# A change to a kernel

A Trainium2 kernel in raw Bass. Each change is traced through the code before it is run; then its result is given, and at the end why.

## The inputs

From the reference program:

~~~python
D_MODEL = 1024
BATCH = 1
SEQ = 256
DEPTH = 2
N_MIXERS = 2
GRID_W = 64
Q_BLOCK = 128
EPS = 1e-6
A_HEAD_DIM = 64
A_N_HEADS = D_MODEL // (2 * A_HEAD_DIM)
A_ROT = A_HEAD_DIM // 4
ROPE_THETA_1D = 500000.0
B_HEAD_DIM = 128
B_N_HEADS = D_MODEL // B_HEAD_DIM
B_N_KV = max(1, B_N_HEADS // 4)
B_GROUP = B_N_HEADS // B_N_KV
ROPE_THETA_AXIAL = 10000.0
D_FF = -(-8 * D_MODEL // (3 * 256)) * 256
N_A_LAYERS = (DEPTH + 1) // 2
N_B_LAYERS = DEPTH // 2
DEPTH_2 = 1
GMLP_WIDTH = 768
GMLP_GROUPS = 4
GMLP_GROUP_DIM = GMLP_WIDTH // GMLP_GROUPS
GMLP_CHUNK = 128
HEAD_DIM = 64
HEADS_PER_GROUP = 4
DILATED_GROUPS = ((128, 1), (512, 4), (2048, 16))
N_ATTN_GROUPS = 3
N_ATTN_HEADS = N_ATTN_GROUPS * HEADS_PER_GROUP
ATTN_WIDTH = N_ATTN_HEADS * HEAD_DIM
ATTN_OUT_WIDTH = HEADS_PER_GROUP * HEAD_DIM
ATTN_BLOCK = 128
ROPE_THETA = 500000.0
ROT_DIM = HEAD_DIM // 4
N_BRANCHES = 2
IN_WIDTH = 2 * GMLP_WIDTH + 3 * ATTN_WIDTH + N_BRANCHES * D_MODEL
D_FF_2 = 2816
def setup_inputs(seed=0):
    out = dict(first_inputs(seed))
    for name, value in second_inputs(seed + 1).items():
        if name != "x":
            out[name + "_2"] = value
    return out
def setup_inputs(seed=0):
    import zlib
    import numpy as np
    out = dict(_drawn_inputs(seed))
    spreads = {}
    factors = {'ada_b': 2.785,
     'norm1_g': 8.0,
     'norm2_g': 5.829,
     'a_lam_q1': 3.585,
     'a_lam_k1': 8.0,
     'a_lam_q2': 8.0,
     'a_subln_g': 8.0,
     'b_qnorm_g': 8.0,
     'b_knorm_g': 8.0,
     'mix_norm_g_2': 4.736,
     'gmlp_norm_g_2': 8.0,
     'ffn_norm_g_2': 10.926,
     'conv_b_2': 31.464,
     'final_norm_g_2': 8.064}
    for name, (base, spread) in spreads.items():
        noise = np.random.default_rng([zlib.crc32(name.encode()), seed]).standard_normal(out[name].shape)
        drawn = base * np.exp(spread * noise) if base else spread * noise
        out[name] = __import__('jax').numpy.asarray(drawn.astype(out[name].dtype))
    for name, factor in factors.items():
        out[name] = (out[name] * factor).astype(out[name].dtype)
    return out
~~~

## The kernel

This version passes the check below. Parts that the changes do not touch are left out, as marked.

~~~python
import math
from contextlib import ExitStack
import numpy as np
import concourse.bass as bass
from concourse import mybir
F32 = mybir.dt.float32
F32R = mybir.dt.float32r
I32 = mybir.dt.int32
ALU = mybir.AluOpType
ACT = mybir.ActivationFunctionType
AX = mybir.AxisListType
P = 128
# ... lines 13 to 23 left out
VECS = 11
W2_COLS = 5888
LAM_INIT = 0.8 - 0.6 * math.exp(-0.3 * 0)
TWO_PI = 2 * math.pi
ROUND = 1.5 * 2.0 ** 23
QKV_A, WO_A, IN_0, OUT_0, QKV_B, WO_B, IN_1, OUT_1 = 0, 24, 32, 76, 98, 110, 118, 162
IN_C, TAIL_C, BR_A, BR_B, OUT_C, UP_C, DOWN_C, END = 184, 228, 230, 236, 238, 246, 290, 312
RAW = 4
SPL = 6
LOOP = 8
TILES_A = [(c, u) for u0 in (0, 2) for c in range(3) for u in (u0, u0 + 1)] + [(c, u) for c in range(3, 6) for u in range(4)]
BANKS_A = (0, 1, 2, 1, 0, 1)
CHUNK_DONE_A = {7: 0, 9: 1, 11: 2, 15: 3, 19: 4, 23: 5}
BANKS_FREE_A = {12: 2, 20: 4}
ADA_SLOTS = 4
EARLY = 10
VECTORS = 12
def fold_table():
    after = dict(zip(range(16, 36), (8, 9, 10, 11, 12, 14, 15, 16, 18, 19, 20, 22, 23, 24, 26, 27, 28, 28, 29, 29)))
    after.update({36: 31, 37: 31, 38: 31, 39: 31})
    for a0, q0 in ((40, 39), (48, 52), (56, 65), (64, 78)):
        after.update({a0 + n: q0 + n * 4 // 3 for n in range(8)})
    after.update(dict(zip(range(72, 80), (88, 89, 91, 92, 93, 94, 96, 97))))
    after.update(dict(zip(range(80, 88), (98, 99, 104, 105, 114, 115, 116, 117))))
    after.update({88 + n: 130 + 3 * n for n in range(8)})
    return after
FOLD_AFTER = fold_table()
LOAD_BEFORE = {**FOLD_AFTER, 33: 29, 34: 30, 35: 31, 36: 32, 37: 32, 38: 33, 39: 33}
# ... lines 52 to 57 stand in the diff
LEAD, LEAD_EV, AHEAD = 3, 2, 2
SCORE_BANKS_A = (0, 4, 0, 2, 0, 2, 0, 2)
PAIR_BANKS_A = (5, 5, 4, 5)
PV_BANKS_A = (5, 6, 7, 5, 6, 7, 6, 7)
CHUNKS_B = (2, 0, 1)
K_STEP_B, K_SCALE_STEP_B = 3, 5
SKEW = 4
def pieces(o):
    return ((0, 4), (4, 8)) if o == 4 else ((0, 2), (2, 4), (4, 6), (6, 8))
def pieces_done(o, t, p):
    first = sum(2 * len(pieces(n)) for n in range(o))
    return first + (p * T + t + 1 if o == 4 else t * len(pieces(o)) + p + 1)
OLD = {0: 0, 1: 1, 4: 2}
TURNED = {0: 0, 1: 1}
HALF = D // 2
SPATIAL_STEP, QK_STEPS = 26, (28, 29, 30)
Y_STEP, ATT_STEP = 31, 48
SCORE_STEPS, PROBT_STEPS, PV_STEPS = (33, 40), (36, 38, 43, 45), (37, 39, 44, 46)
MASK_STEPS, EXP_STEPS = (33, 34, 40, 41), (34, 36, 41, 43)
def c_bank(c):
    return c % 2 if c < 8 else 0
def first_steps(steps, n):
    return {step: index for step, index in steps.items() if index < n}
def at(const, turn=None, per=0):
    return const if turn is None else const + turn * per
def cols(start, turn, per, size):
    first = start if turn is None else start + turn * per
    return slice(first, first + size)
def program(nc, x_in, c_in, ada_w, ada_b, norm1_g, norm2_g, a_w_qkv, a_w_o, lq1, lk1, lq2, lk2,
            subln_g, b_w_qkv, b_w_o, qnorm_g, knorm_g, f_w_in, f_w_out, final_g, positions,
            mix_g, w_in_c, gmlp_g, w_spatial, b_spatial, w_branch_a, w_branch_b, w_out_c, ffn_g_c,
            w_up_c, conv_w, conv_b, w_down_c, final_g_c, rope_a, rope_b, inv_freq, masks, out):
    ctx = ExitStack()
    with ctx:
        def sem(name):
            return ctx.enter_context(nc.semaphore(name))
        def sb(name, shape, dt=F32):
            return ctx.enter_context(nc.sbuf_tensor(name, shape, dt))
        raw = sb("raw", [P, RAW, 2, CH])
        ada = sb("ada", [P, ADA_SLOTS, 2, CH])
        w_hi = sb("w_hi", [P, SPL, 2, CH], F32R)
        w_lo = sb("w_lo", [P, SPL, 2, CH], F32R)
        h_hi = sb("h_hi", [P, KD, S], F32R)
        h_lo = sb("h_lo", [P, KD, S], F32R)
        x = sb("x", [P, T, D])
        ident = sb("ident", [P, P])
        ones = sb("ones", [P, P])
        vecs = sb("vecs", [P, 237])
        cond = sb("cond", [P, KD])
        half = sb("half", [P, 20])
        mod = sb("mod", [P, 8 * VECTORS])
        gains = sb("gains", [P, KD])
        stat = sb("stat", [P, 188])
        ada_acc = sb("ada_acc", [P, 2, CH])
        gate_row = sb("gate_row", [P, D])
        rope_a_sb = sb("rope_a_sb", [P, T, 2, 16])
        rope_c_sb = sb("rope_c_sb", [P, T, 2, 16])
        w_spT = sb("w_spT", [P, 4, P])
        REG_U = 2 * KF * S * 4
        REG_P = T * W2_COLS * 4
        u_base = nc.sbuf_base
        u_base = (u_base + 63) // 64 * 64
        p_base = u_base + REG_U
        arena = sb("arena", [P, (REG_U + REG_P) // 4 + 16])
        def at_u(name, shape, first, dt=F32):
            return nc.alloc_sbuf_tensor_at(name, shape, dt, offset=u_base + 4 * first)
        def at_p(name, shape, first, dt=F32):
            return nc.alloc_sbuf_tensor_at(name, shape, dt, offset=p_base + 4 * first)
        u_hi = at_u("u_hi", [P, KF, S], 0, F32R)
        u_lo = at_u("u_lo", [P, KF, S], KF * S, F32R)
        qkT = at_u("qkT", [P, 16, S], 0)
        prob_a = at_u("prob_a", [P, 2, 2, T, S], 4096)
        rope_t = at_u("rope_t", [P, T, 32, 16], 4096)
        wgt = at_u("wgt", [P, 2, T, S], 6144)
        wgtT = at_u("wgtT", [P, 2, T, S], 7168)
        att = at_u("att", [P, T, D], 8192)
        swap_b = at_u("swap_b", [P, T, 10, P], 2560)
        prob_b = at_u("prob_b", [P, 2, T, S], 5120)
        probT_b = at_u("probT_b", [P, 2, T, S], 6144)
        rope_b_sb = at_u("rope_b_sb", [P, T, 2, P], 7168)
        gain_b = at_u("gain_b", [P, 2, P], 7680)
        table_b = at_u("table_b", [P, T, 2, 2, P], 7936)
        turned = at_u("turned", [P, T, 8, P], 8960)
        mask_sb = at_u("mask_sb", [P, 1152], 3072)
        prob_c = at_u("prob_c", [P, 2, 1152], 4224)
        probT_c = at_u("probT_c", [P, 9, P], 6528)
        y_c = at_u("y_c", [P, T, D], 7680)
        gmlp_row = at_u("gmlp_row", [P, 768], 9728)
        early = at_u("early", [P, EARLY, 2, CH], 0)
        ada_u = at_u("ada_u", [P, D], 10240)
        rope_tc = at_u("rope_tc", [P, T, 24, 16], 10496)
        proj = at_p("proj", [P, T, W2_COLS], 0)
        xn = at_p("xn", [P, T, D], 0)
        square_d = at_p("square_d", [P, 4, P], 2048)
        square_a = at_p("square_a", [P, T, 10, P], 2560)
        hf = at_p("hf", [P, KD, S], 2048)
        hf_mod = at_p("hf_mod", [P, KD // 2, S], 4096)
        xs = at_p("xs", [P, T, D], 2048)
        res = at_p("res", [P, 2 * T, CH], 4096)
        act_s = at_p("act_s", [P, 2, T, HC], 6144)
        act_u = at_p("act_u", [P, 2, T, HC], 7168)
        av = at_p("av", [P, 2, T, CH], 6144)
        conv_t = at_p("conv_t", [P, 2, 2, S], 8192)
# ... lines 161 to 166 stand in the diff
        freq_row = at_p("freq_row", [P, 8], 11392)
        pos_i = at_p("pos_i", [P, T], 11400, I32)
        pos_f = at_p("pos_f", [P, T], 11408)
        ang = at_p("ang", [P, T, 8], 11416)
        ang_n = at_p("ang_n", [P, T, 2, 8], 11432)
        ang_r = at_p("ang_r", [P, T, 2, 8], 11464)
        c_rows = at_p("c_rows", [KD, P], 11504)
        y_hi = at_p("y_hi", [P, 6, S], 0, F32R)
        y_lo = at_p("y_lo", [P, 6, S], W2_COLS, F32R)
        merged = proj[:, :, 1536:1536 + D]
        product = proj[:, :, 1536 + D:3072]
        merged_b = at_p("merged_b", [P, 2 * T, CH], W2_COLS)
        bank = [ctx.enter_context(nc.psum_tensor(f"bank{n}", [P, CH], F32)) for n in range(8)]
        N1_V, N2_V, MIX_V, FFN_V, SUB_V, BSP_V, CONV_V, ADAB_V = 0, 16, 32, 40, 48, 49, 53, 141
        SS, RSTD, MX, NMX, DEN, RDEN, MISC = 0, 20, 40, 72, 104, 136, 168
        MEAN, MEAN_Y, ROOT, ROOT_Y = 176, 180, 184, 186
        neg_lam = stat[:, MISC:MISC + 1]
        raw_in = [sem(f"raw_in{n}") for n in range(RAW)]
        early_in = [sem(f"early_in{n}") for n in range(EARLY)]
        ada_in = [sem(f"ada_in{n}") for n in range(ADA_SLOTS)]
        hi_done = sem("hi_done")
        lo_done = sem("lo_done")
# ... lines 189 to 194 stand in the diff
        vec_in = sem("vec_in")
        side_in = sem("side_in")
        x_load = sem("x_load")
        late_in = [sem(f"late_in{n}") for n in range(4)]
        const_ok = sem("const_ok")
        setup = sem("setup")
        setup_v = sem("setup_v")
        setup_t = sem("setup_t")
        setup_p = sem("setup_p")
        dve = sem("dve")
        dve_conv = sem("dve_conv")
        sq0, sq1 = sem("sq0"), sem("sq1")
        rstd_ok = sem("rstd_ok")
        xn0, xn1 = sem("xn0"), sem("xn1")
        pre_tmp = sem("pre_tmp")
        t_done = sem("t_done")
        raw_x = sem("raw_x")
        hf_ok = sem("hf_ok")
        h_hi_ok, h_lo_ok = sem("h_hi_ok"), sem("h_lo_ok")
        res_ok = sem("res_ok")
        x_ok = sem("x_ok")
        evac = sem("evac")
        gate_mm, gate_ok = sem("gate_mm"), sem("gate_ok")
        bias_zero, bias_in = sem("bias_zero"), sem("bias_in")
        s_act = sem("s_act")
        u_ok = sem("u_ok")
        u_t = sem("u_t")
        u_hi_ok, u_lo_ok = sem("u_hi_ok"), sem("u_lo_ok")
# ... lines 223 to 261 left out
        def _(sp):
# ... lines 263 to 283 left out
            def load_ada(a):
# ... lines 285 to 287 left out
                if a in (14, 15):
                    sp.wait_ge(ada_done, a - 14 + 3)
                if a >= 18:
                    sp.wait_ge(ada_done, a - ADA_SLOTS + 1)
# ... lines 292 to 375 left out
                                 x[:, t, n * HALF:(n + 1) * HALF]).then_inc(stored, 16)
            sp.wait_ge(stored, 32 * T)
        def acc_of(g):
            if g in (1, 8):
                return gate_row[:] if g == 1 else ada_late[:]
            if g in (2, 5):
                return ada_u[:]
            return ada_row[:] if g in (3, 10) else ada_acc[:].rearrange("p a n -> p (a n)")
        def sums_of(g):
            return bank[0 if g == 0 else 6][:, 0:8]
        @block.gpsimd
        def _(pool):
            power = [0]
            nc.gpsimd.memset(ident[:], 0.0).then_inc(const_ok, 1)
            nc.gpsimd.memset(ones[:], 1.0).then_inc(const_ok, 1)
            nc.gpsimd.memset(half[:], -0.5).then_inc(const_ok, 1)
            pool.wait_ge(const_ok, 3)
            nc.gpsimd.affine_select(out=ident[:], in_=ident[:], compare_op=ALU.not_equal, fill=1.0, base=0,
                                    pattern=[[-1, P]], channel_multiplier=1).then_inc(const_ok, 1)
            def bias_row(g):
                layer, j = divmod(g, 6)
                n = GATES.index(g)
                if n:
                    pool.wait_ge(bias_in, 16 * n)
                nc.gpsimd.memset(acc_of(g), 0.0).then_inc(bias_zero, 1)
                pool.wait_ge(bias_zero, n + 1)
                pool.dma_start(acc_of(g)[0:1], ada_b[layer:layer + 1, j * D:(j + 1) * D]).then_inc(bias_in, 16)
            pool.dma_start(w_sp[:], w_spatial[0].rearrange("g t s -> t g s")).then_inc(side_in, 16)
            bias_row(2)
# ... lines 405 to 410 stand in the diff
                power[0] += 1
                pool.wait_ge(pre_tmp, power[0])
                return nc.gpsimd.tensor_tensor(stat[:, RSTD + first:RSTD + first + n],
                                               stat[:, RSTD + first:RSTD + first + n],
                                               half[:, 0:n], ALU.pow)
            def norm(v):
                for t in range(T):
                    pool.wait_ge((sq0, sq1)[t], v + 1)
                    inv_sqrt(t, 1, D).then_inc(rstd_ok, 1)
            def root(r, with_y=False):
                def step(op):
                    op.then_inc(pre_tmp, 1)
                    power[0] += 1
                    pool.wait_ge(pre_tmp, power[0])
                for t in range(T):
                    mean, after, mean_y, after_y, first, second = (stat[:, c:c + 1] for c in (
                        MEAN + 2 * t, MEAN + 2 * t + 1, MEAN_Y + 2 * t, MEAN_Y + 2 * t + 1, ROOT + t, ROOT_Y + t))
                    if with_y:
                        pool.wait_ge(part_sx, 2 * t + 2)
                        step(nc.gpsimd.tensor_scalar(first, mean, after, EPS, ALU.add, ALU.add))
                        step(nc.gpsimd.tensor_scalar(second, first, EPS, mean_y, ALU.mult, ALU.add))
                        pool.wait_ge(part_sq, 4 * r + 2 * t + 2)
                        step(nc.gpsimd.tensor_scalar(second, second, after_y, None, ALU.add))
                        nc.gpsimd.tensor_tensor(second, second, half[:, 0:1], ALU.pow).then_inc(root_ok, 1)
                        nc.gpsimd.tensor_tensor(first, first, half[:, 0:1], ALU.pow).then_inc(root_x, 1)
                    else:
                        pool.wait_ge(part_sq, 4 * r + 2 * t + 2)
                        step(nc.gpsimd.tensor_scalar(first, mean, after, EPS, ALU.add, ALU.add))
                        nc.gpsimd.tensor_tensor(first, first, half[:, 0:1], ALU.pow).then_inc(root_ok, 1)
            norm(0)
            pool.wait_ge(ada_done, 12)
            side = [pool.dma_start(lam_v[:, n, :], v[0].partition_broadcast(P)) for n, v in enumerate((lq1, lk1, lq2, lk2))]
# ... lines 443 to 481 left out
            pool.wait_ge(ada_red, COLUMN[9] + 1)
# ... lines 483 to 497 left out
        def _(act):
# ... lines 499 to 521 left out
            def part_square(r, t, n):
                act.wait_ge(part_x, 4 * r + 2 * t + n + 1)
                span = slice(n * HALF, (n + 1) * HALF)
# ... lines 525 to 541 left out
            def part_operand(o, t, p, gain=None, shift=None):
                k0, k1 = pieces(o)[p]
                act.wait_ge(half_t, pieces_done(o, t, p))
                tok = slice(t * P, (t + 1) * P)
# ... lines 546 to 579 left out
            def take_chunk(base, done, c, b, turn=None):
                act.wait_ge(mm_done, at(base + 4 * (c + 1), turn, LOOP))
# ... lines 582 to 593 left out
            nc.scalar.activation(cond[:], bank[5][:, 0:KD], ACT.Silu).then_inc(setup, 1)
            for n, (src, first, rows, group) in enumerate((
# ... lines 596 to 610 left out
            def high_0(kk):
                act.wait_ge(raw_x, kk + 1)
                act.wait_ge(gain_ok, kk // 2 + 1)
                for k in (2 * kk, 2 * kk + 1):
                    last = nc.scalar.activation(h_hi[:, k], hf[:, k], ACT.Identity, scale=gains[:, k:k + 1],
                                                bias=mod[:, k:k + 1])
                last.then_inc(h_hi_ok, 1)
            act.wait_ge(setup_t, 2)
            nc.scalar.activation(vecs[:], bank[1][:, 0:237], ACT.Copy).then_inc(setup, 1)
# ... lines 620 to 691 left out
            boundary(0, 0, IN_0, gains, mod[:, 24:32])
            def silu(base, f, c, b, turn=None):
                act.wait_ge(mm_done, at(base + 4 * (c + 1), turn, LOOP))
# ... lines 695 to 701 left out
            def feed_forward(base, f, gate_n):
                for j in range(4):
                    split(base + SPL + j)
                silu(base, f, 0, 0)
                for turn in range(5):
                    for j in range(LOOP):
                        if j % 4 == 3:
                            u_high(f, j // 4, j // 4, turn)
                        split(base + 4 + SPL + j, turn)
                        if j % 4 == 3:
                            silu(base, f, 1 + j // 4, 1 - j // 4, turn)
                        if f == 0 and 8 * turn + j in (18, 22):
                            gate_half(gate_n, (8 * turn + j - 18) // 4)
                for k in range(KF - SKEW):
                    if k == 3:
                        u_high(f, NCH_FF - 1, 0)
                    split(base + 4 * NCH_FF + SPL + k)
# ... lines 719 to 721 left out
            boundary(1, 1, QKV_B, gains, mod[:, 48:56])
# ... lines 723 to 802 left out
            boundary(2, 2, IN_1, gains, mod[:, 72:80])
# ... lines 804 to 806 left out
            boundary(3, 3, IN_C, vecs[:, MIX_V:MIX_V + KD])
# ... lines 808 to 825 left out
            def c_exp_of(i):
                act.wait_ge(c_sm, i + 1)
                for t, (first, width) in enumerate(((0, 384), (384, 768))):
# ... lines 829 to 833 left out
            def take_probT(i):
# ... lines 835 to 837 left out
                for q, (first, n) in enumerate(((0, 4), (4, 4), (8, 1))):
# ... lines 839 to 892 left out
            boundary(4, 5, UP_C, vecs[:, FFN_V:FFN_V + KD])
# ... lines 894 to 925 left out
        def _(v_):
            ve = nc.vector
            chain = [0]
            def link(ins):
                chain[0] += 1
                ins.then_inc(dve, 1)
                v_.wait_ge(dve, chain[0])
            def low(m, turn=None):
                if m >= END:
                    return
                m = at(m, turn, LOOP)
                v_.wait_ge(hi_done, m + 1)
                ve.tensor_tensor(w_lo[:, m % SPL], raw[:, m % RAW], w_hi[:, m % SPL].bitcast(F32),
                                 ALU.subtract).then_inc(lo_done, 1)
                if m in TAKE_AFTER:
                    take_vector(TAKE_AFTER[m])
                for a, q in FOLD_AFTER.items():
                    if q == m:
                        fold(a)
            def fold(a):
                g, k = divmod(a, 8)
                tile, arrived, count = ada_tile(a)
                acc, w = acc_of(g), tile.rearrange("p a n -> p (a n)")
                v_.wait_ge(arrived, count)
                if k == 0:
                    if g in SHARED_WITH:
                        v_.wait_ge(ada_red, COLUMN[SHARED_WITH[g]] + 1)
                    if g:
                        v_.wait_ge(ada_done, a)
                    if g in GATES:
                        v_.wait_ge(bias_in, 16 * (GATES.index(g) + 1))
                        ve.scalar_tensor_tensor(out=acc, in0=w, scalar=cond[:, 0:1], in1=acc, op0=ALU.mult,
                                                op1=ALU.add).then_inc(ada_done, 1)
                    else:
# ... lines 960 to 969 stand in the diff
                v_.wait_ge(ada_col, COLUMN[g] + 1)
                ve.scalar_tensor_tensor(out=gains[:], in0=mod[:, 8 * g:8 * g + 8], scalar=1.0,
                                        in1=vecs[:, first:first + KD], op0=ALU.add, op1=ALU.mult).then_inc(gain_ok, 1)
            def operand(v, gain=None, shift=None, column=None, then=None):
                def affine(kk):
                    v_.wait_ge(t_done, 4 * TURNED[v] + kk + 1)
                    for k in (2 * kk, 2 * kk + 1):
                        last = ve.tensor_scalar(hf[:, k], bank[4 + kk][:, k % 2 * S:(k % 2 + 1) * S], gain[:, k:k + 1],
                                                0.0 if shift is None else shift[:, k:k + 1], ALU.mult, ALU.add)
                    last.then_inc(hf_ok, 1)
                for kk in range(4):
                    if v in AFFINE:
                        if kk == 0:
                            affine(0)
                        if kk < 3:
                            affine(kk + 1)
                        v_.wait_ge(hf_ok, 4 * OLD[v] + kk + 1)
                    v_.wait_ge(h_hi_ok, 4 * OLD[v] + kk + 1)
                    out_, hi = h_lo[:, 2 * kk:2 * kk + 2], h_hi[:, 2 * kk:2 * kk + 2].bitcast(F32)
                    ps = bank[4 + kk][:].rearrange("p (k s) -> p k s", k=2)
                    if v in AFFINE:
                        last = ve.tensor_tensor(out_, hf[:, 2 * kk:2 * kk + 2], hi, ALU.subtract)
                    elif column is None:
                        last = ve.tensor_tensor(out_, ps, hi, ALU.subtract)
                    else:
                        last = ve.scalar_tensor_tensor(out=out_, in0=ps, scalar=column, in1=hi, op0=ALU.mult,
                                                       op1=ALU.subtract)
                    last.then_inc(h_lo_ok, 1)
                    if then is not None:
                        then(kk)
            def part_residual(r, s, done, t, n, gated=None):
# ... lines 1001 to 1004 left out
                span = slice(n * HALF, (n + 1) * HALF)
                if gated is not None:
                    v_.wait_ge(gate_ok, 2 * gated + 2)
                    link(ve.tensor_tensor(res[:, 2 * t + n], bank[2 * n + t][:], gate_row[:, span], ALU.mult))
# ... lines 1009 to 1011 left out
                ve.tensor_tensor(x[:, t, span], more, x[:, t, span], ALU.add).then_inc(part_x, 1)
# ... lines 1013 to 1023 left out
            def part_operand(o, t, p, gain=None, shift=None):
                k0, k1 = pieces(o)[p]
                n = pieces_done(o, t, p)
                tok = slice(t * P, (t + 1) * P)
# ... lines 1028 to 1070 left out
            def modulate(h):
                v_.wait_ge(ada_red, h + 1)
                part = lambda row, first: row[:, first:first + 16].rearrange("p (v h q) -> p h v q", v=2, h=2)[:, h]
                ve.tensor_tensor(part(mod, 0), sums_of(h).rearrange("p (v q) -> p v q", v=2), part(vecs, ADAB_V),
                                 ALU.add).then_inc(ada_col, 1)
                v_.wait_ge(ada_col, h + 1)
                ve.scalar_tensor_tensor(out=gains[:, 4 * h:4 * h + 4], in0=mod[:, 8 + 4 * h:12 + 4 * h], scalar=1.0,
                                        in1=vecs[:, N1_V + 4 * h:N1_V + 4 * h + 4], op0=ALU.add,
                                        op1=ALU.mult).then_inc(gain_ok, 1)
                v_.wait_ge(gain_ok, h + 1)
                for kk in (2 * h, 2 * h + 1):
                    v_.wait_ge(raw_x, kk + 1)
                    for k in (2 * kk, 2 * kk + 1):
                        last = ve.tensor_scalar(hf_mod[:, k % 4], hf[:, k], gains[:, k:k + 1], mod[:, k:k + 1],
                                                ALU.mult, ALU.add)
# ... lines 1086 to 1110 left out
            def minus_lambda():
                v_.wait_ge(side_in, 16 * SIDE)
                for n in range(2):
                    ins = ve.tensor_tensor_reduce(out=lam_v[:, 2 * n], in0=lam_v[:, 2 * n], in1=lam_v[:, 2 * n + 1], scale=1.0,
                                                  scalar=0.0, op0=ALU.mult, op1=ALU.add,
                                                  accum_out=stat[:, MISC + 2 + n:MISC + 3 + n])
                ins.then_inc(setup_v, 1)
            def minus_lambda_end():
                v_.wait_ge(setup, 4)
                link(ve.tensor_tensor(neg_lam, stat[:, MISC + 5:MISC + 6], stat[:, MISC + 4:MISC + 5], ALU.subtract))
                link(ve.tensor_scalar(neg_lam, neg_lam, LAM_INIT, None, ALU.subtract))
                link(ve.tensor_scalar(stat[:, MISC + 6:MISC + 7], vecs[:, SUB_V:SUB_V + 1], 1.0 - LAM_INIT, None, ALU.mult))
            def angles():
                link(ve.tensor_copy(pos_f[:], pos_i[:]))
                link(ve.tensor_tensor(ang[:], pos_f[:].unsqueeze(2).to_broadcast([P, T, 8]),
# ... lines 1126 to 1129 left out
                for q, quarter in enumerate((math.pi / 2, 0.0)):
                    n, r = ang_n[:, :, q], ang_r[:, :, q]
                    link(ve.tensor_scalar(n, ang[:], 1 / TWO_PI, quarter / TWO_PI, ALU.mult, ALU.add))
                    link(ve.tensor_scalar(n, n, ROUND, None, ALU.add))
                    link(ve.tensor_scalar(n, n, ROUND, None, ALU.subtract))
                    link(ve.scalar_tensor_tensor(out=r, in0=n, scalar=-hi, in1=ang[:], op0=ALU.mult, op1=ALU.add))
                    link(ve.scalar_tensor_tensor(out=r, in0=n, scalar=-mid, in1=r, op0=ALU.mult, op1=ALU.add))
                    link(ve.scalar_tensor_tensor(out=r, in0=n, scalar=-lo, in1=r, op0=ALU.mult, op1=ALU.add))
                    link(ve.tensor_scalar(r, r, quarter, None, ALU.add))
                    link(ve.tensor_scalar(r, r, PI_IN, -PI_IN, ALU.min, ALU.max))
# ... lines 1140 to 1144 left out
                link(ve.tensor_copy(rope_c_sb[:, :, 1, 8:16], ang_r[:, :, 1]))
            PI_IN = float(np.nextafter(np.float32(math.pi), np.float32(0)))
            def rotate(first, heads, table, tmp, need):
# ... lines 1148 to 1154 left out
                link(last)
                for t in range(T):
                    last = ve.tensor_tensor(q[:, t], q[:, t], table[:, t, 0].unsqueeze(1).to_broadcast([P, heads, 16]), ALU.mult)
                link(last)
                for t in range(T):
                    last = ve.tensor_tensor(q[:, t], q[:, t], tmp[:, t], ALU.add)
                last.then_inc(rope_ok, 1)
            def max_a(i):
                v_.wait_ge(sc_ok, i + 1)
                for c in range(2):
                    n = MX + 4 * i + 2 * c
                    last = ve.tensor_reduce(stat[:, n:n + 2], bank[SCORE_BANKS_A[i] + c][:].rearrange("p (t s) -> p t s", t=2),
                                            AX.X, ALU.max)
                link(last)
# ... lines 1169 to 1197 left out
            for i in range(1, NH + 1):
# ... lines 1199 to 1202 left out
                if 1 <= i <= NH:
# ... lines 1204 to 1206 left out
                    link(ve.reciprocal(r, stat[:, DEN + 4 * h:DEN + 4 * h + 4]))
                    link(ve.scalar_tensor_tensor(out=r[:, 2:4], in0=r[:, 2:4], scalar=neg_lam, in1=stat[:, DEN + 4 * h:DEN + 4 * h + 2],
# ... lines 1209 to 1211 left out
                    for t in range(T):
                        last = ve.scalar_tensor_tensor(out=wgt[:, h % 2, t], in0=prob_a[:, h % 2, 1, t], scalar=r[:, 2 + t:3 + t],
                                                       in1=prob_a[:, h % 2, 0, t], op0=ALU.mult, op1=ALU.add)
# ... lines 1215 to 1233 left out
            boundary(0, 0, 0, IN_0, gains, mod[:, 24:32], gated=0, before=gains_2)
# ... lines 1235 to 1243 left out
            def feed_forward(base, f):
                for j in range(4):
                    low(base + SPL + j)
                glu(f, 0, 0)
                for turn in range(5):
                    for j in range(LOOP):
                        if j % 4 == 3:
                            u_low(f, j // 4, j // 4, turn)
                        low(base + 4 + SPL + j, turn)
                        if j % 4 == 3:
                            glu(f, 1 + j // 4, 1 - j // 4, turn)
                for k in range(KF - SKEW):
                    if k == 3:
                        u_low(f, NCH_FF - 1, 0)
                    low(base + 4 * NCH_FF + SPL + k)
# ... lines 1259 to 1261 left out
            boundary(1, 1, 1, QKV_B, gains, mod[:, 48:56], gated=1, before=gains_3)
            def squares_b(h0, h1):
                q = proj[:, 0, h0 * P:h1 * P].rearrange("p (h d) -> p h d", d=P)
                link(ve.tensor_tensor(square_d[:, 0:h1 - h0], q, q, ALU.mult))
                ve.tensor_reduce(stat[:, SS:SS + 20].rearrange("p (h t) -> p t h", t=2)[:, 0, h0:h1], square_d[:, 0:h1 - h0],
                                 AX.X, ALU.add).then_inc(qk_sq0, 1)
            def rotate_b(h0, h1, a):
# ... lines 1269 to 1279 left out
                link(last)
                link(ve.tensor_tensor(to, q, table_b[:, :, a, 0].unsqueeze(2).to_broadcast([P, T, h1 - h0, P]), ALU.mult))
                return ve.tensor_tensor(to, to, swap_b[:, :, h0:h1], ALU.add)
# ... lines 1283 to 1292 left out
            def query_scales(part):
                v_.wait_ge(qk_r, 9 + part)
                first = 8 * (part - 1)
                link(ve.tensor_scalar(stat[:, RDEN + first:RDEN + first + 8], stat[:, RSTD + first:RSTD + first + 8], P ** -0.5,
                                      None, ALU.mult))
            def max_b(i):
                v_.wait_ge(sc_ok, 8 + i + 1)
                n = MX + 2 * i
                link(ve.tensor_reduce(stat[:, n:n + 2], bank[4 + i % 3][:].rearrange("p (t s) -> p t s", t=2), AX.X, ALU.max))
# ... lines 1302 to 1304 left out
            def norm_b(i):
                v_.wait_ge(exp_ok, 8 + i + 1)
                den = stat[:, DEN + 2 * i:DEN + 2 * i + 2]
                link(ve.reciprocal(den, den))
# ... lines 1309 to 1318 left out
            for m in range(8):
                if m == K_STEP_B:
# ... lines 1321 to 1323 left out
                    link(rotate_b(8, 10, 1))
# ... lines 1325 to 1369 left out
            boundary(2, 2, 2, IN_1, gains, mod[:, 72:80], gated=2, before=gains_5)
            angles()
            feed_forward(IN_1, 1)
            boundary(3, 3, 3, IN_C, vecs[:, MIX_V:MIX_V + KD], gated=3)
# ... lines 1374 to 1381 left out
            def spatial():
# ... lines 1383 to 1390 left out
                for t in range(T):
                    for g in range(4):
                        y = y_c[:, t, 192 * g:192 * g + 192]
                        last = ve.scalar_tensor_tensor(out=y, in0=y, scalar=vecs[:, BSP_V + g:BSP_V + g + 1],
                                                       in1=proj[:, t, 192 * g:192 * g + 192], op0=ALU.add, op1=ALU.mult)
# ... lines 1396 to 1401 left out
            def mask_and_max(i):
# ... lines 1403 to 1405 left out
                for t, (first, width) in enumerate(((0, P), (384, S))):
                    for g in range(3):
                        c0 = first + g * width
                        last = ve.scalar_tensor_tensor(out=prob_c[:, i % 2, c0:c0 + width], in0=bank[2 + 3 * (i % 2) + g][:, t * S:t * S + width],
                                                       scalar=0.125, in1=mask_sb[:, c0:c0 + width], op0=ALU.mult, op1=ALU.add)
                link(last)
                for t, (first, width) in enumerate(((0, 384), (384, 768))):
                    n = MX + 2 * i + t
                    last = ve.tensor_reduce(stat[:, n:n + 1], prob_c[:, i % 2, first:first + width], AX.X, ALU.max)
                link(last)
                ve.tensor_scalar(stat[:, NMX + 2 * i:NMX + 2 * i + 2], stat[:, MX + 2 * i:MX + 2 * i + 2], -1.0, None,
                                 ALU.mult).then_inc(c_sm, 1)
            def head_out(h):
                v_.wait_ge(c_pv, h + 1)
                den = stat[:, DEN + 2 * h:DEN + 2 * h + 2]
                link(ve.reciprocal(den, den))
# ... lines 1422 to 1449 left out
            def gated_a(t, n):
# ... lines 1451 to 1454 left out
                span = slice(n * HALF, (n + 1) * HALF)
                ve.tensor_tensor(merged[:, t, span], bank[2 * n + t][:], proj[:, t, 3840 + n * CH:3840 + (n + 1) * CH],
                                 ALU.mult)
            def merge(t, n):
# ... lines 1459 to 1462 left out
                span = slice(n * HALF, (n + 1) * HALF)
                link(ve.tensor_tensor(product[:, t], bank[4 + 2 * n + t][:], proj[:, t, 4864 + n * CH:4864 + (n + 1) * CH],
                                      ALU.mult))
                ve.tensor_tensor(merged[:, t, span], merged[:, t, span], product[:, t], ALU.add).then_inc(merge_ok, 1)
# ... lines 1467 to 1483 left out
            boundary(4, 5, 5, UP_C, vecs[:, FFN_V:FFN_V + KD])
            def conv(c, b, turn=None):
                v_.wait_ge(av_t, at(c + 1, turn, 2))
                a = bank[4 + b][:].rearrange("p (k s) -> p k s", k=2)
                for tap in (2, 1, 0):
                    d = 2 - tap
                    for k in range(2):
                        w = vecs[:, cols(CONV_V + KF * tap + 2 * c + k, turn, 4, 1)]
                        o = conv_t[:, b, k]
                        if tap == 2:
                            last = ve.tensor_scalar(o, a[:, k], w, vecs[:, cols(CONV_V + KF * 3 + 2 * c + k, turn, 4, 1)],
                                                    ALU.mult, ALU.add)
                        else:
                            last = ve.scalar_tensor_tensor(out=o[:, d:S], in0=a[:, k, 0:S - d], scalar=w, in1=o[:, d:S],
                                                           op0=ALU.mult, op1=ALU.add)
# ... lines 1499 to 1528 left out
            def part_out(t):
                v_.wait_ge(root_ok, 2 * 5 + t + 1)
                for n in range(2):
                    span = slice(n * HALF, (n + 1) * HALF)
# ... lines 1533 to 1541 left out
        def _(pe):
            mm = nc.tensor.matmul
            def wide(m, u, b, v, turn=None, wait_operand=False, wait_1=None):
# ... lines 1545 to 1549 left out
                for t in range(T):
# ... lines 1551 to 1553 left out
                    for k in range(2):
                        hi, lo = (h[:, 2 * u + k, t * P:(t + 1) * P] for h in (h_hi, h_lo))
                        mm(o, hi, w_hi[:, s, k], start=(u == 0 and k == 0), stop=False)
                        mm(o, hi, w_lo[:, s, k], start=False, stop=False)
                        last = mm(o, lo, w_hi[:, s, k], start=False, stop=(u == 3 and k == 1))
                last.then_inc(mm_done, 1)
            def tall(m, a_hi, a_lo, k, first, last_k, base=0, order=(0, 1), wait_zero=None):
                pe.wait_ge(lo_done, m + 1)
                s = m % SPL
                for n in order:
                    if n == 0 and wait_zero is not None:
                        pe.wait_ge(*wait_zero)
                    for t in range(T):
                        o = bank[base + 2 * n + t][:]
                        hi, lo = (h[:, k, t * P:(t + 1) * P] for h in (a_hi, a_lo))
                        mm(o, hi, w_hi[:, s, n], start=first, stop=False)
                        mm(o, hi, w_lo[:, s, n], start=False, stop=False)
                        last = mm(o, lo, w_hi[:, s, n], start=False, stop=last_k)
                last.then_inc(mm_done, 1)
            def half_tall(m, a_hi, a_lo, k, n, first=False):
                pe.wait_ge(lo_done, m + 1)
                s = m % SPL
                for t in range(T):
                    o = bank[2 * n + t][:]
                    hi, lo = (h[:, k, t * P:(t + 1) * P] for h in (a_hi, a_lo))
                    mm(o, hi, w_hi[:, s, n], start=first, stop=False)
                    mm(o, hi, w_lo[:, s, n], start=False, stop=False)
                    last = mm(o, lo, w_hi[:, s, n], start=False, stop=False)
                if n == 0:
                    last.then_inc(mm_done, 1)
            def first_wide(m0, o, src):
                for t in range(T):
                    for u in range(4):
# ... lines 1587 to 1592 left out
                        for k in range(2):
                            hi, lo = (h[:, 2 * u + k, t * P:(t + 1) * P] for h in (h_hi, h_lo))
                            mm(bank[t][:], hi, w_hi[:, s, k], start=(u == 0 and k == 0), stop=False)
                            mm(bank[t][:], hi, w_lo[:, s, k], start=False, stop=False)
                            last = mm(bank[t][:], lo, w_hi[:, s, k], start=False, stop=(u == 3 and k == 1))
                        if t == T - 1:
                            last.then_inc(mm_done, 1)
            def part_tall(m0, a_hi, a_lo, k0, count, t, n, base=0, only=False, last_k=True, wait_low=None, mid=None):
                for j in range(count):
# ... lines 1602 to 1607 left out
                    out_ = bank[base + 2 * n + t][:]
                    hi, lo = (h[:, k0 + j, t * P:(t + 1) * P] for h in (a_hi, a_lo))
                    mm(out_, hi, w_hi[:, s, n], start=(only and j == 0), stop=False)
                    mm(out_, hi, w_lo[:, s, n], start=False, stop=False)
                    last = mm(out_, lo, w_hi[:, s, n], start=False, stop=(last_k and j == count - 1))
# ... lines 1613 to 1615 left out
            def last_tall(m0, a_hi, a_lo, k0, count=SKEW, base=0, only=False, between=None, mid=None, wait_low=None, after_first=None):
                for t in range(T):
                    for n in range(2):
                        last = part_tall(m0, a_hi, a_lo, k0, count, t, n, base, only, wait_low=wait_low,
# ... lines 1620 to 1626 left out
            def half_transposes(o, t, src, halves=(0, 1)):
                for h in halves:
                    if o == 4:
                        pe.wait_ge(merge_ok, 2 * h + t + 1)
                    elif o == 5:
                        pe.wait_ge((scaled_a, scaled_d)[h], 2 * 4 + t + 1)
                    else:
                        pe.wait_ge((scaled_a, scaled_d)[h], 2 * o + t + 1)
                    for k in range(4 * h, 4 * h + 4):
                        if o == 4:
                            to = bank[4 + 2 * h + t][:, k % 4 * P:(k % 4 + 1) * P]
                        else:
                            to = bank[4 + k // 2][:, k % 2 * S + t * P:k % 2 * S + (t + 1) * P]
                        last = nc.tensor.transpose(to, src[:, t, k * P:(k + 1) * P], ident[:])
                        if k + 1 in [k1 for k0, k1 in pieces(o)]:
                            last.then_inc(half_t, 1)
            def transposes(v, src):
                for t in range(T):
                    pe.wait_ge((xn0, xn1)[t], TURNED[v] + 1)
                    for kk in range(4):
                        if t == 0 and kk == 3 and v == 7:
                            pe.wait_ge(xn1, TURNED[v] + 1)
                        for k in range(2):
                            last = nc.tensor.transpose(bank[4 + kk][:, k * S + t * P:k * S + (t + 1) * P],
                                                       src[:, t, (2 * kk + k) * P:(2 * kk + k + 1) * P], ident[:])
                        if t == T - 1:
                            last.then_inc(t_done, 1)
            def reduce_vector(g):
# ... lines 1655 to 1660 stand in the diff
            def reduce_after(m):
                if m in REDUCE_AFTER:
                    reduce_vector(REDUCE_AFTER[m])
            def gate(n, h):
                g = GATES[n]
                if h == 0:
                    pe.wait_ge(ada_done, 8 * (g + 1))
                if 2 * n + h:
                    pe.wait_ge(gate_ok, 2 * n + h)
                mm(bank[7][:], ones[:], acc_of(g)[:, h * CH:(h + 1) * CH], start=True, stop=True).then_inc(gate_mm, 1)
            pe.wait_ge(const_ok, 4)
            pe.wait_ge(c_load, 16)
            nc.tensor.transpose(bank[5][:, 0:KD], c_rows[:], ident[0:KD, 0:KD]).then_inc(setup_t, 1)
            transposes(0, xn)
            pe.wait_ge(vec_in, 16 * VECS)
            nc.tensor.transpose(bank[1][:, 0:53], stage_v[0:53, 0, :], ident[0:53, 0:53])
            nc.tensor.transpose(bank[1][:, CONV_V:CONV_V + 88], stage_v[0:88, 1, :], ident[0:88, 0:88])
            nc.tensor.transpose(bank[1][:, ADAB_V:ADAB_V + 96], stage_v[0:96, 2, :], ident[0:96, 0:96]).then_inc(setup_t, 1)
            reduce_vector(0)
            def tile_a(m):
                c, u = TILES_A[m]
                wide(QKV_A + m, u, BANKS_A[c], 0, wait_operand=True)
            for m in range(8):
                if m == 4:
                    pe.wait_ge(raw_x, 4)
                tile_a(m)
                if m == 4:
                    reduce_vector(1)
# ... lines 1689 to 1701 left out
            def scores_a(i):
# ... lines 1703 to 1713 left out
                for t in range(T):
                    for c in range(2):
                        last = mm(bank[SCORE_BANKS_A[i] + c][:, t * S:(t + 1) * S], qkT[64 * c:64 * c + 64, i, t * P:(t + 1) * P],
# ... lines 1717 to 1754 left out
            def times_v_a(h):
# ... lines 1756 to 1758 left out
                for t in range(T):
                    for k in range(2):
                        last = mm(bank[PV_BANKS_A[h]][:, t * P:(t + 1) * P], wgtT[:, h % 2, k, t * P:(t + 1) * P],
# ... lines 1762 to 1800 left out
            def feed_forward(base, f, v, gate_n, then):
                first_wide(base, v, xn)
                for turn in range(5):
                    for j in range(LOOP):
                        if j % 4 == 3:
                            u_transpose(f, j // 4, j // 4, turn)
                        wide(base + 4 + j, j % 4, 1 - j // 4, v, turn)
                        reduce_after(base + 4 + 8 * turn + j)
                        if f == 0 and 8 * turn + j in (16, 20):
                            gate(gate_n, (8 * turn + j - 16) // 4)
                down = base + 4 * NCH_FF
# ... lines 1812 to 1845 left out
            def scores_b(i):
# ... lines 1847 to 1850 left out
                for t in range(T):
                    last = mm(bank[4 + i % 3][:, t * S:(t + 1) * S], qkT[:, i, t * P:(t + 1) * P], qkT[:, 8 + i // 4, :],
# ... lines 1853 to 1861 left out
            def times_v_b(p):
# ... lines 1863 to 1866 left out
                for h in (2 * p, 2 * p + 1):
                    pe.wait_ge(wgt_ev, 8 + h + 1)
                    v0 = 1280 + h // 4 * P
                    for k in range(2):
                        last = mm(bank[7][:, h % 2 * S:h % 2 * S + S], proj[:, k, v0:v0 + P], probT_b[:, h % 2, k],
# ... lines 1872 to 1942 left out
            def spatial():
                pe.wait_ge(gm_v, 1)
                for t in range(T):
                    for g in range(4):
                        last = mm(bank[4 + 2 * t + g // 2][:, g % 2 * 192:g % 2 * 192 + 192], w_spT[:, g],
# ... lines 1948 to 1961 left out
            def scores(pair):
# ... lines 1963 to 1967 left out
                for g in range(3):
                    q = (4 * g + 2 * pair) // 2
                    for t, width in enumerate((P, S)):
                        for h in range(2):
                            rows = slice(64 * h, 64 * h + 64)
                            last = mm(bank[2 + 3 * h + g][:, t * S:t * S + width], qkT[rows, q, t * P:(t + 1) * P],
# ... lines 1974 to 1978 left out
            def prob_transposes(h):
                pe.wait_ge(c_exp, h + 1)
                for n, (t, g, k, c0) in enumerate(tiles):
# ... lines 1982 to 1984 left out
            def times_v(h):
                pe.wait_ge(c_pev, h + 1)
                for n, (t, g, k, c0) in enumerate(tiles):
                    v0 = 3072 + 64 * (4 * g + h)
                    last = mm(bank[4 + 3 * (h % 2)][:, 256 + t * 64:320 + t * 64], probT_c[:, n], proj[:, k, v0:v0 + 64],
                              start=(n in (0, 3)), stop=(n in (2, 8)))
                last.then_inc(c_pv, 1)
            for m in range(24, 47):
# ... lines 1993 to 2015 left out
                elif m < 46:
# ... lines 2017 to 2020 left out
                    for t in range(T):
# ... lines 2022 to 2024 left out
                        for k in range(4):
                            hi, lo = (h[:, 4 * j + k, t * P:(t + 1) * P] for h in (h_hi, h_lo))
                            mm(o, hi, whi[:, k], start=(j == 0 and k == 0), stop=False)
                            mm(o, hi, wlo[:, k], start=False, stop=False)
                            last = mm(o, lo, whi[:, k], start=False, stop=(j == 1 and k == 3))
# ... lines 2030 to 2060 left out
            def av_transpose(c, b, turn=None):
                pe.wait_ge(av_ok, at(c + 1, turn, 2))
                for half_, bk in enumerate((4 + b, 6 + b)):
# ... lines 2064 to 2118 left out
~~~

## The check

Each version is built for the chip and then run in the instruction-level simulator with its race detector on. The run must end, and the outputs must be finite and agree with the reference within bounds. A version can fail by a data race, a semaphore race, a deadlock, NaN or inf, wrong values, a read of memory that it has not written, or a refusal by the build. The simulator fills memory that was never written with NaN and refuses most reads of bytes that still belong to an earlier tile.

## Change 1, to the kernel above

~~~diff
--- before.py
+++ after.py
@@ -52,6 +52,7 @@
 REDUCE_AFTER = {59: 6, 72: 7, 93: 9}
 TAKE_AFTER = {68: 6, 81: 7, 99: 9}
 GATES = (2, 5, 8, 11)
+BY_BLOCKS = (6, 7, 9)
 COLUMN = {g: n for n, g in enumerate(g for g in range(VECTORS) if g not in GATES)}
 SHARED_WITH = {4: 0, 6: 4, 7: 6, 9: 7, 10: 3}
 QK_STEPS_A = {13: 0, 14: 1, 15: 2, 16: 3, 18: 4, 19: 5, 20: 6, 21: 7}
@@ -161,6 +162,8 @@
         row = at_p("row", [P, D], 9216)
         ada_late = at_p("ada_late", [P, D], 8192)
         ada_row = at_p("ada_row", [P, D], 9216)
+        same_lane = at_p("same_lane", [P, 4, 32], 10240)
+        block_sums = at_p("block_sums", [P, 32], 10368)
         stage_v = at_p("stage_v", [P, 3, P], 10752)
         lam_v = at_p("lam_v", [P, 4, 64], 11136)
         w_sp = at_p("w_sp", [P, 4, P], 9216)
@@ -189,6 +192,7 @@
         mm_done = sem("mm_done")
         ada_done = sem("ada_done")
         table_ok = sem("table_ok")
+        lane_ok, blocks_ok = sem("lane_ok"), sem("blocks_ok")
         ada_red = sem("ada_red")
         ada_col = sem("ada_col")
         c_load = sem("c_load")
@@ -405,6 +409,12 @@
             pool.wait_ge(side_in, 16)
             nc.gpsimd.affine_select(out=w_sp[:], in_=w_sp[:], compare_op=ALU.is_ge, fill=0.0, base=0,
                                     pattern=[[0, 4], [-1, P]], channel_multiplier=1).then_inc(setup_p, 1)
+            lanes = same_lane[:].rearrange("p a n -> p (a n)")
+            nc.gpsimd.memset(lanes, 0.0).then_inc(lane_ok, 1)
+            for n, d in enumerate((-3, -2, -1, 0, 1, 2, 3)):
+                pool.wait_ge(lane_ok, n + 1)
+                nc.gpsimd.affine_select(out=lanes, in_=lanes, compare_op=ALU.not_equal, fill=1.0, base=32 * d,
+                                        pattern=[[-1, P]], channel_multiplier=1).then_inc(lane_ok, 1)
             def inv_sqrt(first, n, width):
                 nc.gpsimd.tensor_scalar(stat[:, RSTD + first:RSTD + first + n], stat[:, SS + first:SS + first + n],
                                         1.0 / width, EPS, ALU.mult, ALU.add).then_inc(pre_tmp, 1)
@@ -960,10 +970,24 @@
                         ve.tensor_scalar(acc, w, cond[:, 0:1], None, ALU.mult).then_inc(ada_done, 1)
                 else:
                     v_.wait_ge(ada_done, a)
-                    ve.scalar_tensor_tensor(out=acc, in0=w, scalar=cond[:, k:k + 1], in1=acc, op0=ALU.mult,
-                                            op1=ALU.add).then_inc(ada_done, 1)
+                    last = ve.scalar_tensor_tensor(out=acc, in0=w, scalar=cond[:, k:k + 1], in1=acc, op0=ALU.mult, op1=ALU.add)
+                    if k < 7 or g not in BY_BLOCKS:
+                        last.then_inc(ada_done, 1)
+                    else:
+                        link(last)
+                        link(ve.transpose(w, acc))
+                        v_.wait_ge(ada_red, COLUMN[g])
+                        ve.tensor_reduce(block_sums[:], w.rearrange("p (b r) -> p b r", r=32), AX.X, ALU.add).then_inc(ada_done, 1)
             def take_vector(g):
                 v_.wait_ge(ada_red, COLUMN[g] + 1)
+                if g in BY_BLOCKS:
+                    for b in range(4):
+                        lanes = slice(32 * b, 32 * b + 32)
+                        last = ve.tensor_tensor(mod[lanes, 8 * g:8 * g + 8],
+                                                bank[6][lanes, 0:32].rearrange("p (q b) -> p b q", b=4)[:, b],
+                                                vecs[lanes, ADAB_V + 8 * g:ADAB_V + 8 * g + 8], ALU.add)
+                    last.then_inc(ada_col, 1)
+                    return
                 ve.tensor_tensor(mod[:, 8 * g:8 * g + 8], sums_of(g), vecs[:, ADAB_V + 8 * g:ADAB_V + 8 * g + 8],
                                  ALU.add).then_inc(ada_col, 1)
             def make_gains(first, g):
@@ -1655,6 +1679,11 @@
                 pe.wait_ge(ada_done, 8 * (g + 1))
                 if g:
                     pe.wait_ge(ada_col, COLUMN[g])
+                if g in BY_BLOCKS:
+                    pe.wait_ge(lane_ok, 8)
+                    mm(bank[6][:, 0:32], same_lane[:].rearrange("p a n -> p (a n)"), block_sums[:], start=True,
+                       stop=True).then_inc(ada_red, 1)
+                    return
                 for q in range(8):
                     last = mm(sums_of(g)[:, q:q + 1], acc_of(g)[:, q * P:(q + 1) * P], ones[:, 0:1], start=True, stop=True)
                 last.then_inc(ada_red, 1)
~~~

### Trace

1. The diff, hunk by hunk.
 - `BY_BLOCKS = (6, 7, 9)` selects three vectors.
 - `same_lane` [P, 4, 32] is placed at P-region word 10240 and `block_sums` [P, 32] at 10368.
 - Semaphores `lane_ok` and `blocks_ok` are added.
 - The gpsimd queue gains one memset and seven `affine_select`s on `same_lane`.
 - `fold`, at k == 7 of g in `BY_BLOCKS`, gains a transpose into the weight tile and a `tensor_reduce` into `block_sums`, which now carries `ada_done`.
 - `take_vector` gets four 32-partition adds from bank 6, columns 0:32.
 - `reduce_vector` gets one matmul with N = 32 instead of eight with N = 1.

2. Placement. `same_lane` holds 128 words, 10240 to 10368, and `block_sums` 32 words, 10368 to 10400. `row` and `ada_row` end at 9216 + 1024 = 10240; `conv_t` and `ada_late` end at 9216; `stage_v` starts at 10752. `proj` alone overlaps: its t = 1 row starts at 5888, so words 10240 to 10400 are columns 4352 to 4512 of t = 1. The A projection uses 3072 columns and the B projection 1536. Only the IN_C projection, tiles 184 on, reaches there. The last reader of either buffer is `reduce_vector(9)`, after tile 93. The copy that fills those columns waits on `mm_done` of a much later tile, and the Trainium skill's TensorE page says matmuls start and end in program order. Those bytes are therefore free throughout the new use.

3. Contents of `same_lane`. The select keeps the input where 32d + p - i is nonzero and fills 1.0 where it is zero, so d = -3 sets i = p - 96, d = 0 sets i = p, and d = 3 sets i = p + 96. Seven passes set every pair with p - i a multiple of 32. The result is symmetric, so the stationary orientation is immaterial. First trip: the memset brings `lane_ok` to 1 and n = 0 waits 1. Middle: n = 3 waits 4. Last: n = 6 waits 7 and raises it to 8. Each in-place pass waits for the one before, and PE has `pe.wait_ge(lane_ok, 8)`. The producer is complete before the first read.

4. The index algebra. The Trainium skill's VectorE page gives the transpose as independent 32x32 blocks, so w[32i + j, 32b + r] = acc[32i + r, 32b + j]. Reducing r gives block_sums[32i + j, b], the sum over quadrant i of column 32b + j. The matmul adds the four quadrants at the same lane: bank6[m, b] is the full sum of column 32b + m % 32, on all 128 partitions. The old layout wants mod[32B + j, 8g + q] equal to column 128q + 32B + j, hence block index 4q + B. `rearrange("p (q b) -> p b q", b=4)[:, b]` picks column 4q + b on lanes 32b to 32b + 32. Check: q = 7, B = 3 gives block 31, column 992 + j = 7·128 + 96 + j. The values agree, still with fp32 arithmetic.

5. The fold's ordering. For a = 55: `link(last)` waits for acc, `link(ve.transpose(w, acc))` waits for w, then the reduce reads w. Those same-engine read-after-writes have semaphore waits, as the VectorE page requires. The transpose overwrites w after the accumulate that read it has finished. Can a DMA refill the tile while the reduce reads it? The load of a = 59 waits `sp.wait_ge(ada_done, a - ADA_SLOTS + 1)`, which is 56, and the 56th increment now belongs to the `tensor_reduce`. `ada_tile` is left out, but a ≥ 18 goes by that slot wait. There is exactly one `ada_done` increment per fold, so every count downstream stands.

6. Reuse of acc. g = 6, 7 and 9 all map to `ada_acc`. `fold(56)` waits `ada_red` ≥ 5, `fold(72)` waits ≥ 6, and gpsimd clears the accumulator for 11 after `pool.wait_ge(ada_red, COLUMN[9] + 1)`. Those follow the matmul, which follows the reduce, which follows the transpose's read. No early overwrite exists.

7. Can the added `v_.wait_ge(ada_red, COLUMN[g])` lock up? COLUMN is {0:0, 1:1, 3:2, 4:3, 6:4, 7:5, 9:6, 10:7}. For g = 6 it waits 4, already demanded by `fold(48)` through SHARED_WITH[6] = 4; for g = 7 it waits 5, demanded by `fold(56)`; for g = 9 it waits 6, demanded by `fold(72)`. It is redundant, and it keeps `block_sums` from being overwritten before the previous matmul.

8. Does PE stall in a cycle? After tile 59 PE waits `ada_done` 56, made after `low(61)`, since 52 + 28 // 3 = 61. With six split slots, tile 61 needs the slot of tile 55, long finished. After 72 it needs `low(74)`; after 93 it needs `low(97)`, whose slot was held by tile 91. The added vector work waits only on its own `dve` count and on the satisfied `ada_red`. No cycle appears.

9. Bank 6. The matmul writes columns 0:32 where 0:8 were written before; `start=True` already affected the whole bank. Before the next reduction, `pe.wait_ge(ada_col, COLUMN[g])` is 5 for g = 7, supplied by take 6, and 6 for g = 9. The four adds run in order on the vector queue and only the last carries `ada_col`; the queue is FIFO by the PSUM page. For g = 9, could the boundary's transposes into bank 6 meet the read? `low(99)` is the last trip of the feed-forward's final loop, 32 + 44 + 6 + 17, so the take precedes the vector's boundary work. `half_transposes` writes bank 6 for h = 1 only after `scaled_d`; the instruction raising that is left out, but it gates this bank and covers columns 0:8 as much as 8:32. The left-out `u_transpose` bank choice cannot be confirmed from the page; the feed-forward's printed gate uses bank 7.

10. Operand legality. Each add has one PSUM and one SBUF input, all starting at partition 32b, with [32, 8] shapes and an fp32 output. The matmul has fp32 [128, 128] and [128, 32] operands into one bank. gpsimd touches SBUF only. The transpose has both dimensions divisible by 32, SBUF to SBUF, in fp32; whether the builder takes 1024 columns in one instruction is unstated, though the Trainium skill's DMA page asks only that both dims divide by 32. `blocks_ok` is never used and harms nothing. The other vectors take the old branches unchanged.

11. Weighing. No certain fault was found. The riskiest new access is the transpose overwriting the weight tile, closed by moving `ada_done` to the `tensor_reduce`; next is the wider read of bank 6, held by `ada_red` and `ada_col`. Remaining doubt lies in the builder's view of the wide fp32 transpose and the left-out bank users. The forecast is that the version will pass.

Verdict before the run: it passes the check (chance of passing: 86 in 100).

### Result

The version passed the check.

## Why change 1 passed

A near version was refused by the build:

~~~text
AssertionError: ran out of SBUF while allocating tensor arena (dt.float32[128, 23056]); need 92224B, have 91648B (base=137696, top=229344)
  line 2145, in kernel: program(nc, *args, out)
  line 124, in program: arena = sb("arena", [P, (REG_U + REG_P) // 4 + 16])
  line 96, in sb: return ctx.enter_context(nc.sbuf_tensor(name, shape, dt))
~~~

From that version to this one:

~~~diff
--- before.py
+++ after.py
@@ -105,6 +105,4 @@
         ones = sb("ones", [P, P])
         vecs = sb("vecs", [P, 237])
-        same_lane = sb("same_lane", [P, 4, 32])
-        block_sums = sb("block_sums", [P, 32])
         cond = sb("cond", [P, KD])
         half = sb("half", [P, 20])
@@ -165,4 +163,6 @@
         ada_late = at_p("ada_late", [P, D], 8192)
         ada_row = at_p("ada_row", [P, D], 9216)
+        same_lane = at_p("same_lane", [P, 4, 32], 10240)
+        block_sums = at_p("block_sums", [P, 32], 10368)
         stage_v = at_p("stage_v", [P, 3, P], 10752)
         lam_v = at_p("lam_v", [P, 4, 64], 11136)
~~~

Space is where the change could most easily have broken. `same_lane` takes 4 · 32 · 4 = 512 bytes per partition and `block_sums` 128. Allocated with `sb` ahead of `arena`, as in the near version, these 640 bytes leave 91648 of the 92224 that `arena` needs, 576 short. By those figures, without them 92288 bytes remain, 64 to spare.

The passing version uses `at_p("same_lane", [P, 4, 32], 10240)` and `at_p("block_sums", [P, 32], 10368)`, which add nothing: they name words inside `arena`. The deciding rule comes from the message: every `sb` allocation must fit below `top`.

Aliasing brings another risk, that another tenant uses words 10240 to 10400. `row` and `ada_row` end at 10240 and `stage_v` begins at 10752. `proj` covers them as columns 4352 to 4512 of its second row. The A projection fills only 3072 columns and B 1536, so the first writer there is IN_C, from tile 184, long after `REDUCE_AFTER` places the last reader at tile 93.

Within the fold, `ada_done` moved to the `tensor_reduce`, so the load of tile 59, which waits for 56, cannot refill the weight tile during the transpose and reduce.

The trace in hindsight. The forecast was right. Step 2 decided it: it showed words 10240 to 10400 free until IN_C. Step 5 closed the refill of the weight tile, and step 4 the column mapping. The trace formed no SBUF total, so it missed that the aliasing itself is what fits the budget: 640 separate bytes would not have fitted. The pass settles, for the build and simulator, the doubt in step 10 about the wide fp32 transpose and that in step 9 about left-out users of bank 6; step 9 also rested on the left-out line that raises `scaled_d`. A chip run was not run.

To carry over. When a change adds small buffers to a kernel whose SBUF is nearly full, check whether they are separate allocations or views inside an existing arena, and for views find the next writer of the same words after the last new read.
